# A change to a kernel

A Trainium2 kernel in raw Bass for eight cores. Each change is traced through the code before it is run; then its result is given, and at the end why.

## The inputs

From the reference program:

~~~python
D_MODEL = 1024
BATCH = 1
SEQ = 1024
DEPTH = 2
N_MIXERS = 4
HEAD_DIM = 64
N_HEADS = D_MODEL // HEAD_DIM
D_FF = 4 * D_MODEL
Q_BLOCK = 128
ROPE_THETA = 500000.0
ROT_DIM = HEAD_DIM // 4
RMS_EPS = 1e-6
NEG_INF = -1e30
FORCE_SCORE = 1e9
POOL_WINDOWS = (2, 4, 8, 16)
POOL_GROUP = D_MODEL // len(POOL_WINDOWS)
CONV_WIDTH = 3
NSA_KV_HEADS = 4
NSA_GROUP = N_HEADS // NSA_KV_HEADS
CMP_BLOCK = 32
CMP_STRIDE = 16
SLC_BLOCK = 64
SLC_TOPK = 16
WIN = 512
CMP_HIDDEN = 256
kernel_name = "hybrid_fox_pool_conv_nsa_trunk"
~~~

The reference program's inputs, by name, type and shape, before any split over the cores:

~~~text
x: float32 [1, 1024, 1024]
positions: int32 [1024]
l0_norm_mix: float32 [1024]
l0_fox_w_qkv: float32 [1024, 3072]
l0_fox_w_f: float32 [1024, 16]
l0_fox_b_f: float32 [16]
l0_fox_w_o: float32 [1024, 1024]
l0_norm_mlp: float32 [1024]
l0_mlp_w1: float32 [1024, 4096]
l0_mlp_w2: float32 [4096, 1024]
l1_norm_mix: float32 [1024]
l1_pool_w: float32 [4, 256, 256]
l1_pool_scale: float32 [1024]
l1_norm_mlp: float32 [1024]
l1_mlp_w1: float32 [1024, 4096]
l1_mlp_w2: float32 [4096, 1024]
l2_norm_mix: float32 [1024]
l2_conv_w_in: float32 [1024, 3072]
l2_conv_w: float32 [3, 1024]
l2_conv_w_out: float32 [1024, 1024]
l2_norm_mlp: float32 [1024]
l2_mlp_w1: float32 [1024, 4096]
l2_mlp_w2: float32 [4096, 1024]
l3_norm_mix: float32 [1024]
l3_nsa_w_in: float32 [1024, 2608]
l3_nsa_cmp_pe_k: float32 [32, 64]
l3_nsa_cmp_w1_k: float32 [2048, 256]
l3_nsa_cmp_w2_k: float32 [256, 64]
l3_nsa_cmp_pe_v: float32 [32, 64]
l3_nsa_cmp_w1_v: float32 [2048, 256]
l3_nsa_cmp_w2_v: float32 [256, 64]
l3_nsa_w_o: float32 [1024, 1024]
l3_norm_mlp: float32 [1024]
l3_mlp_w1: float32 [1024, 4096]
l3_mlp_w2: float32 [4096, 1024]
final_norm: float32 [1024]
~~~

## The kernel

This version passes the check below. Parts that the changes do not touch are left out, as marked.

~~~python
from contextlib import ExitStack
import numpy as np
import concourse.bass as bass
from concourse import mybir
F32 = mybir.dt.float32
F32R = mybir.dt.float32r
ACT = mybir.ActivationFunctionType
ALU = mybir.AluOpType
CORES = 8
T = 1024
D = 1024
P = 128
KD = D // P
HEADS = 16
HD = 64
PAIRS = HEADS // 2
FF = 4096
NF = FF // P
WINDOWS = (2, 4, 8, 16)
HALO = max(WINDOWS)
OWN = T // CORES
QN = OWN + HALO
Q2 = 2 * QN
FIRST_Q = T - QN
NT = T // P
HALF = 512
VQ = 256
VG = VQ + HEADS
V0_ORDER = (4, 5, 6, 7, 0, 1, 2, 3)
X_PIECES = [(0, HALF, HALF + 2 * P), (0, HALF + 2 * P, T), (0, 0, HALF)] + [(k, 0, T) for k in range(1, KD)]
FIRST_PIECES = len(X_PIECES) - KD + 1
SCALE = HD ** -0.5
EPS = 1e-6
NEG = -1e30
KB = 1024
ARENA = 206 * KB
RING_A, RING_B = 4, 16
SQ_BUFS = 3
STAT_BEHIND = 0
SPLIT_AHEAD = 14
STAT_AT = 14
O_EARLY = 2
O_AHEAD = 5
O_LAST = 4
GROUP = HALF // P
STACK = (slice(0, HALO), slice(32, 32 + HALO), slice(64, 64 + HALO))
STACKED = STACK[2].stop
GROUPS = NF // GROUP
FIRST_GROUPS = 3
KPAIRS = KD // 2
POOL_AT = 6
POOL_EARLY = 1
POOL_BEFORE_STAT = 2
WINDOWS_AHEAD = 4
FIRST_LIMIT = 8
FIRST_AHEAD = 2
UP1_AHEAD = 15
TAIL_AHEAD = 8
def unit_order():
    order = [("k", 0), ("q", 0)]
    for p in range(PAIRS - 1):
        order += [("q", p + 1), ("k", p + 1)]
        if p in (2, 4):
            order += [("v", p // 2, 0), ("v", p // 2, 1)]
    order += [("v", 3, 0), ("v", 3, 1)]
    order += [("o", j) for j in range(KD)]
    order += [("up0", f) for f in range(NF)]
    for j in range(KD):
        order += [("dn0", j, part) for part in range(NF // KD)]
        if j == POOL_AT:
            order.append(("pool", 0))
    order.append(("pool", 1))
    order += [("up1", c, kk) for kk in range(KPAIRS) for c in range(FIRST_GROUPS)]
# ... lines 74 to 79 left out
UNITS = unit_order()
U = {name: n for n, name in enumerate(UNITS)}
FIRST_B = U["o", 0]
UP1_ORDER = [name for name in UNITS if name[0] == "up1"]
def build(nc, weights, w_vg, x_t, x_own, b_f, gains, pool_scale, key_cols, mask, tri_in, ident_in, band_in, band_halo_in,
          gain_out, out):
    ctx = ExitStack()
    with ctx:
        def sem(name):
            return ctx.enter_context(nc.semaphore(name))
        base = (nc.sbuf_base + 31) // 32 * 32
        ctx.enter_context(nc.sbuf_tensor("arena", [P, ARENA // 4], F32))
        def at(name, shape, dt, off):
            return nc.alloc_sbuf_tensor_at(name, shape, dt, offset=base + off)
        ident = at("ident", [P, P], F32, 0)
        ident_r = at("ident_r", [P, P], F32R, 512)
        ones = at("ones", [P, P], F32, 1024)
# ... lines 97 to 100 left out
        band = at("window_band", [P, len(WINDOWS) * OWN], F32, 4512)
# ... lines 102 to 109 left out
        GT = NT * HEADS
# ... lines 111 to 114 left out
        XG = 16 * KB
        xg = at("x_gain_parts", [P, 2 * KD * T], F32R, XG)
        VK = 80 * KB
# ... lines 118 to 123 left out
        RA = 112 * KB
        LP = 144 * KB
        x_stage = [at(f"x_stage{k}", [P, T], F32, LP + 4 * KB * k) for k in range(KD)]
        vg_raw = at("w_vg_raw", [P, KD * VG], F32, RA)
        vg_lo = at("w_vg_lo", [P, KD * VG], F32R, RA)
        vg_hi = at("w_vg_hi", [P, KD * VG], F32R, RA + 4 * KD * VG)
        mask_f32 = at("mask_f32", [P, 2 * Q2], F32, LP + 33 * KB)
        logit = [at(f"logit{i}", [P, NT * Q2], F32, LP + 9216 * i) for i in range(2)]
        p_lo = [at(f"p_lo{i}", [P, NT * Q2], F32R, LP + 9216 * i) for i in range(2)]
        p_hi = [at(f"p_hi{i}", [P, NT * Q2], F32R, LP + 18432 + 9216 * i) for i in range(2)]
        max_tmp = [at(f"max_tmp{i}", [P, NT * Q2 // 2], F32, LP + 18432 + 9216 * i) for i in range(2)]
        OT = 180 * KB
        o_t = at("attn_out_parts", [P, PAIRS * Q2], F32R, OT)
        HT = 189 * KB
        q_hi = [at(f"q_hi{i}", [P, Q2], F32R, HT + 1152 * i) for i in range(2)]
        q_lo = [at(f"q_lo{i}", [P, Q2], F32R, HT + 2304 + 1152 * i) for i in range(2)]
        SC = HT + 4608
        sum_tmp = at("sum_tmp", [P, NT * Q2 // 2], F32, SC)
        max_all = at("max_all", [P, Q2], F32, SC + 4608)
        rstd_row = at("rstd_row", [P, QN], F32, SC + 5760)
        sum_own = at("sum_own", [P, QN], F32, SC + 6912)
        row_inv = at("row_inv", [P, QN], F32, SC + 7488)
        o_f32 = at("attn_out_f32", [P, QN], F32, SC + 8064)
        q_half = at("q_half", [P, QN], F32, SC + 8640)
        q_f32 = at("q_f32", [P, QN], F32, SC + 9216)
        diag = at("rstd_diagonals", [P, 2 * P], F32, SC)
        h_t = at("h_parts", [P, KD * Q2], F32R, HT)
        g_t = at("pool_in_parts", [P, KD * Q2], F32R, OT)
        hid = at("hidden_parts", [P, NF * Q2], F32R, LP)
        z_hi, z_lo = (at(n, [P, D], F32R, HT + 4 * KB * i) for i, n in enumerate(("pool_z_hi", "pool_z_lo")))
        m_t = at("mlp1_in_parts", [P, KD * 2 * OWN], F32R, LP)
        band_hi, band_lo = (at(n, [P, len(WINDOWS) * OWN], F32R, LP + 8 * KB + 2 * KB * i) for i, n in enumerate(
            ("window_band_hi", "window_band_lo")))
        band_stack = at("window_band_halo_parts", [STACKED, len(WINDOWS) * HALO], F32R, LP + 12 * KB)
        hid1 = [at(f"hidden_parts_1_{i}", [P, GROUP * 2 * OWN], F32R, LP + 18 * KB + 4 * KB * i) for i in range(3)]
        gain_row = at("gain_row", [P, D], F32, LP + 32 * KB)
        hid_nat = [at(f"hidden_nat{i}", [P, HALF], F32, OT + 2 * KB * i) for i in range(3)]
        x_nat = at("x_nat", [P, D], F32, HT)
        y_nat = at("y_nat", [P, D], F32, HT + 4 * KB)
        S2 = 198 * KB
        half_sb = [at(f"half_sb{i}", [P, 2 * QN], F32, S2 + 1152 * i) for i in range(2)]
        act_sb = [at(f"act_sb{i}", [P, 2 * QN], F32, S2 + 2304 + 1152 * i) for i in range(3)]
        both_sb = at("down_halves", [P, 2 * QN], F32, S2)
        z_stack = [at(f"pool_z_halo_parts{g}", [STACKED, 2 * P], F32R, off) for g, off in enumerate(
            (S2 + 1152, S2 + 3200, S2 + 6400, 1536))]
        y_sq = at("y_squares", [P, HALF], F32, S2)
        st_row = at("rstd_own_row", [P, QN], F32, S2 + 5760)
        st_ms = at("own_mean_square", [P, QN], F32, 1536)
        def ring_slot(n, off):
            return (at(f"w_raw{n}", [P, 1024], F32, off), at(f"w_lo{n}", [P, 1024], F32R, off),
                    at(f"w_hi{n}", [P, 1024], F32R, off + 4 * KB))
# ... lines 175 to 179 left out
        slot_q0 = ring_slot("q0", LP + 18432)
        def slot_of(u):
            if u == 1:
                return slot_q0
            return ring_a[(u + RING_A - 1) % RING_A] if u < FIRST_B else ring_b[(u - FIRST_B) % RING_B]
        ps = ctx.enter_context(nc.psum_tensor("acc", [P, 8 * HALF], F32))
        def bank(b, n=HALF):
            return ps[:, b * HALF:b * HALF + n]
        ident_s, mask_s, gains_s, bf_s, tri_s = (sem(n) for n in ("ident_in", "mask_in", "gains_in", "bf_in", "tri_in"))
        keys_s, pscale_s, band_s, band_halo_s, xr_s, gout_s = (sem(n) for n in (
            "keys_in", "pscale_in", "band_in", "band_halo_in", "residual_in", "gain_row_in"))
        x_in = [sem(f"x_in{i}") for i in range(len(X_PIECES))]
        vg_in = [sem(f"w_vg_in{i}") for i in range(KD)]
        vg_hi_done, vg_lo_done = sem("w_vg_hi"), sem("w_vg_lo")
        w_in_a = [sem(f"w_in_a{i}") for i in range(RING_A)]
        w_in_b = [sem(f"w_in_b{i}") for i in range(RING_B)]
        w_hi, w_lo, dn0_used, up1_used, dn1_used = (sem(n) for n in ("w_hi", "w_lo", "dn0_used", "up1_used", "dn1_used"))
        consts_ready, q_zeroed, e_zeroed = sem("consts_ready"), sem("q_zeroed"), sem("e_zeroed")
        xg_hi, xg_lo, sq_done, sq_added = sem("xg_hi"), sem("xg_lo"), sem("sq_done"), sem("sq_added")
        stat_full, ms_done, rt_done, newton, rstd_done = (sem(n) for n in ("stat_full", "ms_done", "rt_done", "newton",
                                                                            "rstd_done"))
        diag_done, row_full, row_done = sem("diag_done"), sem("row_full"), sem("row_done")
        gate_step, gate_act = sem("gate_step"), sem("gate_act")
        col_full, ncol_done = sem("col_full"), sem("ncol_done")
        proj_full = sem("proj_full")
        v_hi_done, v_lo_done = sem("v_hi_done"), sem("v_lo_done")
        scale_done, k_hi_done, k_lo_done = sem("scale_done"), sem("k_hi_done"), sem("k_lo_done")
        q_half_done, q_step, q_hi_done, q_lo_done = (sem(n) for n in ("q_half_done", "q_step", "q_hi_done", "q_lo_done"))
        s_full, s_used = sem("s_full"), sem("s_used")
        max_step, max_done, sub_done, exp_done = sem("max_step"), sem("max_done"), sem("sub_done"), sem("exp_done")
        p_hi_done, p_lo_done = sem("p_hi_done"), sem("p_lo_done")
        sum_step, sum_full, sum_packed, inv_done = sem("sum_step"), sem("sum_full"), sem("sum_packed"), sem("inv_done")
        pv_full, o_done, o_hi_done, o_lo_done = sem("pv_full"), sem("o_done"), sem("o_hi_done"), sem("o_lo_done")
        o_full, dn0_full, z_full = sem("o_full"), sem("dn0_full"), sem("z_full")
        x1_step, x2_step, x3_done = sem("x1_step"), sem("x2_step"), sem("x3_done")
        h_hi, h_lo, g_hi, g_lo, m_hi, m_lo = (sem(n) for n in ("h_hi", "h_lo", "g_hi", "g_lo", "m_hi", "m_lo"))
        sq1_step, sq2_done, sq2_added, sq3_done = (sem(n) for n in ("sq1_step", "sq2_done", "sq2_added", "sq3_done"))
# ... lines 217 to 221 left out
        z_hi_done, z_lo_done, z_twice_done, band_hi_done, band_lo_done, pooled = (sem(n) for n in (
            "z_hi_done", "z_lo_done", "z_twice_done", "band_hi_done", "band_lo_done", "pooled"))
# ... lines 224 to 235 left out
        PROJ = {name: n for n, name in enumerate(proj)}
        K1_BANK, COL_BANK = 3, 7
        LATER_V_BANKS = (4, 5, 0, 1, 2, 3, 4, 5)
        V_PAIR = {1: 2, 2: 4, 3: PAIRS - 1}
# ... lines 240 to 247 left out
        def proj_bank(n):
            return proj_banks[n]
        PV_BANKS = [6] * (PAIRS - 1) + [4]
        O_BANKS, DN0_BANKS = tuple(range(KD)), (6, 7)
        O_STAT_BANK, DN0_STAT_BANKS, POOL_STAT_BANK = 7, (4, 5), 5
        def z_psum(g):
            return bank(g)[:, 0:2 * P], bank(g)[0:HALO, 2 * P:4 * P]
        def pooled_psum(j):
            return bank(4 + j % 4, P)
        BAND_HALVES = [slice(i * 2 * OWN, (i + 1) * 2 * OWN) for i in range(2)]
        SS = VG + 16
        def xr_cols(j, first=0):
            return slice(j * QN + first, (j + 1) * QN)
        def tokens3(a, n, j0, j1, c0, c1):
            return a[:, :].rearrange("p (k n) -> p k n", n=n)[:, j0:j1, c0:c1]
        def up_banks(i):
            v = ps[:, 2 * (i % 3) * HALF:(2 * (i % 3) + 2) * HALF].rearrange("p (b n) -> p b n", n=HALF)
            return v[:, :, 0:QN], v[:, :, QN:Q2]
# ... lines 266 to 303 left out
        LIMIT = split_limits()
        @block.sync
        def _(sp):
            def load_unit(u):
                if u < FIRST_B:
                    if u >= RING_A:
                        sp.wait_ge(*used(u - RING_A))
                    elif u == 1:
                        sp.wait_ge(sq_done, KD - 1)
                        sp.wait_ge(xg_lo, FIRST_PIECES + KD - 2)
                    elif u:
                        sp.wait_ge(proj_full, NT)
                    s = w_in_a[(u + RING_A - 1) % RING_A]
                else:
                    b = u - FIRST_B
                    if b < 2:
                        sp.wait_ge(*used(u - RING_A))
                    elif b == 2:
                        sp.wait_ge(row_done, 1)
                    elif b == 3:
                        sp.wait_ge(s_full, NT * PAIRS)
                    elif b < RING_B - 2:
                        sp.wait_ge(proj_full, len(proj))
                    elif b < RING_B:
                        sp.wait_ge(pv_full, PAIRS)
                    else:
                        sp.wait_ge(*used(u - RING_B))
                    s = w_in_b[b % RING_B]
                sp.dma_start(slot_of(u)[0][:, :], weights[u]).then_inc(s, 16)
            for n, (k, c0, c1) in enumerate(X_PIECES):
                sp.dma_start(x_stage[k][:, c0:c1], x_t[k][:, c0:c1]).then_inc(x_in[n], 16)
                if k:
                    c = slice(k * VG, (k + 1) * VG)
                    sp.dma_start(vg_raw[:, c], w_vg[k]).then_inc(vg_in[k], 16)
            load_unit(0)
            sp.dma_start(ident[:, :], ident_in).then_inc(ident_s, 16)
            sp.dma_start(mask_f32[:, :], mask).then_inc(mask_s, 16)
            sp.dma_start(bf_sb[:, :], b_f.to_broadcast([P, HEADS])).then_inc(bf_s, 16)
            sp.dma_start(keys_sb[:, :], key_cols).then_inc(keys_s, 16)
            sp.dma_start(tri[:, :], tri_in).then_inc(tri_s, 16)
            sp.dma_start(pscale_sb[:, :], pool_scale).then_inc(pscale_s, 16)
            sp.dma_start(band[:, :], band_in).then_inc(band_s, 16)
            sp.dma_start(band_halo[:, :], band_halo_in).then_inc(band_halo_s, 16)
            for u in range(1, RING_A):
                load_unit(u)
            for u in range(RING_A, len(UNITS)):
                load_unit(u)
                if u == RING_A + 1:
                    sp.wait_ge(ncol_done, 1)
                    sp.dma_start(xr[:, :], x_own).then_inc(xr_s, 16)
                if u == U["up1", FIRST_GROUPS, 0]:
                    sp.wait_ge(dn0_full, KD)
                    sp.dma_start(gain_row[:, :], gain_out.to_broadcast([P, D])).then_inc(gout_s, 16)
            for i in range(2):
                sp.wait_ge(y_done[i], 1)
                sp.dma_start(out[:, i * HALF:(i + 1) * HALF], y_nat[:, i * HALF:(i + 1) * HALF]).then_inc(y_out[i], 16)
            for i in range(2):
                sp.wait_ge(y_out[i], 16)
        @block.gpsimd
        def _(gp):
            gp.memset(ones[:, :], 1.0).then_inc(consts_ready, 1)
            for i in range(2):
                gp.memset(q_hi[i][:, :].bitcast(F32), 0.0).then_inc(q_zeroed, 1)
                gp.memset(q_lo[i][:, :].bitcast(F32), 0.0).then_inc(q_zeroed, 1)
            gp.memset(gate_e[:, 0:HEADS], 0.0).then_inc(e_zeroed, 1)
            for p in range(PAIRS):
                gp.wait_ge(max_step, 3 * p + 3)
                gp.partition_all_reduce(max_all[:, :], max_tmp[p % 2][:, 0:Q2], P, bass.bass_isa.ReduceOp.max).then_inc(max_done, 1)
            n = KD * QN
            gp.wait_ge(x1_step, 2 * KD)
            gp.wait_ge(up_full, 4)
            gp.tensor_tensor(sq_r[:, :], xr[:, :], xr[:, :], ALU.mult).then_inc(sq1_step, 1)
            for step in range(3):
                n //= 2
                gp.wait_ge(sq1_step, step + 1)
                gp.tensor_tensor(sq_r[:, 0:n], sq_r[:, 0:n], sq_r[:, n:2 * n], ALU.add).then_inc(sq1_step, 1)
            gp.wait_ge(hid_lo, NF // 2)
            gp.wait_ge(inv1_step, 2)
            for g in range(len(WINDOWS)):
                gp.memset(z_stack[g][:, :].bitcast(F32), 0.0).then_inc(stacks_zeroed, 1)
            for j in range(1, KD - 1):
                if j == 1:
                    gp.wait_ge(sq2_done, 1)
                else:
                    gp.wait_ge(sq2_added, j - 1)
                gp.wait_ge(sq2_done, j + 1)
                gp.tensor_tensor(sq_r[:, 0:QN], sq_r[:, 0:QN], sq_r[:, j * QN:(j + 1) * QN], ALU.add).then_inc(sq2_added, 1)
            gp.wait_ge(dn0_full, KD)
            gp.memset(band_stack[:, :].bitcast(F32), 0.0).then_inc(stacks_zeroed, 1)
        def split_wait(eng, u):
            if u < FIRST_B:
                eng.wait_ge(w_in_a[(u + RING_A - 1) % RING_A], 16 * (u // RING_A + 1))
            else:
                b = u - FIRST_B
                eng.wait_ge(w_in_b[b % RING_B], 16 * (b // RING_B + 1))
        @block.scalar
        def _(act):
            split_at = [0]
            def split_until(n):
                for u in range(split_at[0], min(n, len(UNITS))):
                    raw, _, hi = slot_of(u)
                    split_wait(act, u)
                    act.activation(hi[:, :], raw[:, :], ACT.Copy).then_inc(w_hi, 1)
                    split_at[0] = u + 1
            def root(i, n, ms, rt):
                act.wait_ge(ms_done, i + 1)
                act.activation(rt[:, 0:n], ms[:, 0:n], ACT.Sqrt).then_inc(rt_done, 1)
            def v_part(q, t):
                n = PROJ["v", q, t]
                act.wait_ge(proj_full, n + 1)
                if q == 0:
                    act.wait_ge(gate_step, 1 if t >= 4 else 2)
                elif t == 0:
                    act.wait_ge(pv_full, 2 * q)
                act.activation(v_hi[:, t * VQ:(t + 1) * VQ], bank(proj_bank(n), VQ), ACT.Copy,
                               scale=rstd_col[:, t:t + 1]).then_inc(v_hi_done, 1)
            def k_part(p, c):
                n = PROJ["k", p, c]
                act.wait_ge(proj_full, n + 1)
                act.activation(k_hi[:, c * HALF:(c + 1) * HALF], bank(proj_bank(n)), ACT.Copy).then_inc(k_hi_done, 1)
            def q_halves(p):
                n = PROJ["q", p]
                act.wait_ge(proj_full, n + 1)
                if p:
                    act.wait_ge(q_step, 2 * p - 1)
                act.activation(q_half[:, :], ps[:, proj_bank(n) * HALF + QN:proj_bank(n) * HALF + Q2], ACT.Copy).then_inc(q_half_done, 1)
            def q_high(p):
                act.wait_ge(q_step, 2 * p + 2)
                if p == 0:
                    act.wait_ge(q_zeroed, 4)
                for half in range(2):
                    r = slice(half * HD, (half + 1) * HD)
                    act.activation(q_hi[p % 2][r, half * QN:(half + 1) * QN], q_f32[r, :], ACT.Copy).then_inc(q_hi_done, 1)
            act.dma_start(gain_sb[:, :], gains).then_inc(gains_s, 16)
            act.dma_start(vg_raw[:, 0:VG], w_vg[0]).then_inc(vg_in[0], 16)
            act.wait_ge(consts_ready, 1)
            act.activation(fin[:, 6:7], ones[:, 0:1], ACT.Sqrt).then_inc(consts_ready, 1)
            act.wait_ge(gains_s, 16)
            for n, (k, c0, c1) in enumerate(X_PIECES):
                act.wait_ge(x_in[n], 16)
                act.activation(xg[:, k * T + c0:k * T + c1], x_stage[k][:, c0:c1], ACT.Copy, scale=gain_sb[:, k:k + 1]).then_inc(xg_hi, 1)
                if n == 0 or k:
                    c = slice(k * VG, (k + 1) * VG)
                    act.wait_ge(vg_in[k], 16)
                    act.activation(vg_hi[:, c], vg_raw[:, c], ACT.Copy).then_inc(vg_hi_done, 1)
                if n < FIRST_PIECES - 1:
                    continue
# ... lines 451 to 476 left out
            def logits(p, t):
                s = NT * p + t
                act.wait_ge(s_full, s + 1)
                for half in range(2):
                    c0 = (s % 4) * HALF + half * QN
                    act.activation(logit[p % 2][:, t * Q2 + half * QN:t * Q2 + (half + 1) * QN], ps[:, c0:c0 + QN], ACT.Identity,
                                   bias=ncol[:, t * HEADS + 2 * p + half:t * HEADS + 2 * p + half + 1],
                                   scale=key_scale[:, t:t + 1]).then_inc(s_used, 1)
            def pack_sums(pair):
                act.wait_ge(sum_full, pair + 1)
                if pair:
                    act.wait_ge(inv_done, pair)
                for half in range(2):
                    r = slice(half * HD, (half + 1) * HD)
                    act.activation(sum_own[r, :], bank(7)[r, half * QN:(half + 1) * QN], ACT.Copy).then_inc(sum_packed, 1)
            def attn_out(pair):
                act.wait_ge(o_done, 2 * pair + 2)
                act.activation(o_t[:, pair * Q2:pair * Q2 + QN], o_f32[:, :], ACT.Copy).then_inc(o_hi_done, 1)
            def probs(p, h):
                act.wait_ge(sub_done, 2 * p + h + 1)
                c = slice(h * NT * Q2 // 2, (h + 1) * NT * Q2 // 2)
                act.activation(logit[p % 2][:, c], logit[p % 2][:, c], ACT.Exp).then_inc(exp_done, 1)
            def prob_part(p, h):
                c = slice(h * NT * Q2 // 2, (h + 1) * NT * Q2 // 2)
                act.wait_ge(exp_done, 2 * p + h + 1)
                act.activation(p_hi[p % 2][:, c], logit[p % 2][:, c], ACT.Copy).then_inc(p_hi_done, 1)
# ... lines 503 to 512 left out
            q_halves(1)
            act.activation(fin[:, 6:7], ones[:, 0:1], ACT.Exp).then_inc(consts_ready, 1)
            q_high(1)
            split_until(7)
# ... lines 517 to 578 left out
            def hid_part(i):
                act.wait_ge(up_sq, i + 1)
                act.activation(tokens3(hid, Q2, 2 * i, 2 * i + 2, 0, QN), act_sb[i % 3][:, :].rearrange("p (b n) -> p b n", n=QN),
                               ACT.Copy).then_inc(hid_hi, 1)
            act.activation(fin[:, 6:7], ones[:, 0:1], ACT.Sqrt).then_inc(consts_ready, 1)
            for i in range(NF // 2):
                a = act_sb[i % 3]
# ... lines 586 to 598 left out
            def z_part(g):
                act.wait_ge(z_full, g + 1)
                act.wait_ge(stacks_zeroed, len(WINDOWS))
                own, halo = z_psum(g)
                act.activation(z_stack[g][STACK[0], :], halo, ACT.Copy).then_inc(z_hi_done, 1)
                act.activation(z_hi[:, g * 2 * P:(g + 1) * 2 * P], own, ACT.Copy).then_inc(z_hi_done, 1)
                act.wait_ge(z_hi_done, 2 * g + 1)
                act.activation(z_stack[g][STACK[2], :], z_stack[g][STACK[0], :].bitcast(F32), ACT.Copy).then_inc(z_twice_done, 1)
# ... lines 607 to 618 left out
            act.wait_ge(rstd_done, 2)
            act.wait_ge(band_s, 16)
            act.wait_ge(band_halo_s, 16)
            for c in BAND_HALVES:
                act.activation(band_hi[:, c], band[:, c], ACT.Copy, scale=pool_rstd[:, 0:1]).then_inc(band_hi_done, 1)
                if c.start == 0:
                    act.wait_ge(stacks_zeroed, len(WINDOWS) + 1)
# ... lines 626 to 636 left out
            for b in range(2):
                act.wait_ge(nat_full, b + 1)
                act.activation(x_nat[:, b * HALF:(b + 1) * HALF], bank(4 + b), ACT.Copy).then_inc(nat_done, 1)
            def positive(c):
                act.wait_ge(up1_used, UP1_ORDER.index(("up1", c, KPAIRS - 1)) + 1)
                if c >= 3:
                    act.wait_ge(turned, c - 2)
                act.activation(hid_nat[c % 3][:, :], bank(c % 4), ACT.Relu).then_inc(relu1, 1)
                act.wait_ge(relu1, c + 1)
                act.activation(hid_nat[c % 3][:, :], hid_nat[c % 3][:, :], ACT.Square).then_inc(sq1, 1)
            def hid1_part(c):
                act.wait_ge(turned, c + 1)
                if c >= 3:
                    act.wait_ge(dn1_used, GROUP * (c - 2))
                act.activation(tokens3(hid1[c % 3], 2 * OWN, 0, GROUP, 0, OWN), bank(4 + c % 2).rearrange("p (i n) -> p i n", n=OWN),
                               ACT.Copy).then_inc(hid1_hi, 1)
# ... lines 653 to 662 left out
            for b in range(2):
                act.wait_ge(y_sum, b + 1)
                act.activation(y_sq[:, :], y_nat[:, b * HALF:(b + 1) * HALF], ACT.Square, accum_out=fin[:, b:b + 1]).then_inc(ss_done, 1)
                if b == 0:
                    act.wait_ge(ss_done, 1)
# ... lines 668 to 670 left out
            act.wait_ge(y_gain, 1)
            act.activation(y_nat[:, 0:HALF], y_nat[:, 0:HALF], ACT.Copy, scale=fin[:, 6:7]).then_inc(y_done[0], 1)
        @block.vector
        def _(dve):
            split_at = [0]
            def split_until(n):
                for u in range(split_at[0], min(n, len(UNITS))):
                    raw, lo, hi = slot_of(u)
                    dve.wait_ge(w_hi, u + 1)
                    dve.tensor_tensor(lo[:, :], raw[:, :], hi[:, :].bitcast(F32), ALU.subtract).then_inc(w_lo, 1)
                    split_at[0] = u + 1
            def rstd(i, full, src, n, ms, rt, r0, nw, dst):
                dve.wait_ge(*full)
                dve.tensor_scalar(ms[:, 0:n], src, 1.0 / D, EPS, ALU.mult, ALU.add).then_inc(ms_done, 1)
                dve.wait_ge(rt_done, i + 1)
                dve.reciprocal(r0[:, 0:n], rt[:, 0:n]).then_inc(newton, 1)
# ... lines 687 to 694 left out
            def v_part(q, t):
                dve.wait_ge(v_hi_done, NT * q + (V0_ORDER.index(t) if q == 0 else t) + 1)
                c = slice(t * VQ, (t + 1) * VQ)
                dve.scalar_tensor_tensor(v_lo[:, c], bank(proj_bank(PROJ["v", q, t]), VQ), rstd_col[:, t:t + 1],
                                         v_hi[:, c].bitcast(F32), ALU.mult, ALU.subtract).then_inc(v_lo_done, 1)
            def k_part(p, c):
                dve.wait_ge(k_hi_done, 2 * p + c + 1)
                cols = slice(c * HALF, (c + 1) * HALF)
                dve.tensor_tensor(k_lo[:, cols], bank(proj_bank(PROJ["k", p, c])), k_hi[:, cols].bitcast(F32),
                                  ALU.subtract).then_inc(k_lo_done, 1)
            def q_scaled(p):
                dve.wait_ge(q_half_done, p + 1)
                dve.tensor_tensor(q_f32[:, :], bank(proj_bank(PROJ["q", p]), QN), q_half[:, :], ALU.add).then_inc(q_step, 1)
                dve.wait_ge(q_step, 2 * p + 1)
                if p == 0:
                    dve.wait_ge(row_done, 1)
                dve.tensor_tensor(q_f32[:, :], q_f32[:, :], rstd_row[:, :], ALU.mult).then_inc(q_step, 1)
            def q_low(p):
                for half in range(2):
                    r, c = slice(half * HD, (half + 1) * HD), slice(half * QN, (half + 1) * QN)
                    dve.wait_ge(q_hi_done, 2 * p + half + 1)
                    dve.tensor_tensor(q_lo[p % 2][r, c], q_f32[r, :], q_hi[p % 2][r, c].bitcast(F32), ALU.subtract).then_inc(q_lo_done, 1)
            def squares_sum(k):
                if k >= 2:
                    dve.wait_ge(sq_added, k - 1)
                dve.wait_ge(sq_done, k + 1)
                dve.tensor_tensor(sq_sum[:, :], (sq_x[0] if k == 1 else sq_sum)[:, :], sq_x[k % SQ_BUFS][:, :], ALU.add).then_inc(sq_added, 1)
            for n, (k, c0, c1) in enumerate(X_PIECES):
                dve.wait_ge(xg_hi, n + 1)
                dve.scalar_tensor_tensor(xg[:, (KD + k) * T + c0:(KD + k) * T + c1], x_stage[k][:, c0:c1], gain_sb[:, k:k + 1],
                                         xg[:, k * T + c0:k * T + c1].bitcast(F32), ALU.mult, ALU.subtract).then_inc(xg_lo, 1)
                if n == 0 or k:
                    c = slice(k * VG, (k + 1) * VG)
                    dve.wait_ge(vg_hi_done, k + 1)
                    dve.tensor_tensor(vg_lo[:, c], vg_raw[:, c], vg_hi[:, c].bitcast(F32), ALU.subtract).then_inc(vg_lo_done, 1)
                if k >= 2:
                    squares_sum(k - 1)
# ... lines 732 to 738 left out
            def gate_rows(t0, t1):
                dve.tensor_tensor(g3(gate_z)[:, t0:t1], ps[:, :].rearrange("p (t n) -> p t n", n=HALF)[:, t0:t1, VQ:VG],
                                  rstd_col[:, t0:t1].unsqueeze(2).broadcast_to([P, t1 - t0, HEADS]), ALU.mult).then_inc(gate_step, 1)
# ... lines 742 to 781 left out
            def inverse_sums(p):
                dve.wait_ge(sum_packed, 2 * p + 2)
                dve.reciprocal(row_inv[:, :], sum_own[:, :]).then_inc(inv_done, 1)
            def attn_out(p):
                dve.wait_ge(inv_done, p + 1)
                dve.wait_ge(pv_full, p + 1)
                if p:
                    dve.wait_ge(o_lo_done, p)
                for half in range(2):
                    r, c = slice(half * HD, (half + 1) * HD), slice(half * QN, (half + 1) * QN)
                    dve.tensor_tensor(o_f32[r, :], bank(PV_BANKS[p])[r, c], row_inv[r, :], ALU.mult).then_inc(o_done, 1)
            def attn_part(p):
                dve.wait_ge(o_hi_done, p + 1)
                dve.tensor_tensor(o_t[:, p * Q2 + QN:(p + 1) * Q2], o_f32[:, :], o_t[:, p * Q2:p * Q2 + QN].bitcast(F32),
                                  ALU.subtract).then_inc(o_lo_done, 1)
            def maximum(p):
                n = NT * Q2
                dve.wait_ge(s_used, 2 * NT * (p + 1))
                for step in range(3):
                    n //= 2
                    if step:
                        dve.wait_ge(max_step, 3 * p + step)
                    a = logit[p % 2] if step == 0 else max_tmp[p % 2]
                    dve.tensor_tensor(max_tmp[p % 2][:, 0:n], a[:, 0:n], a[:, n:2 * n], ALU.max).then_inc(max_step, 1)
            def shifted(p, h):
                dve.wait_ge(max_done, p + 1)
                v = logit[p % 2][:, :].rearrange("p (t n) -> p t n", n=Q2)[:, h * NT // 2:(h + 1) * NT // 2, :]
                dve.tensor_tensor(v, v, max_all[:, :].unsqueeze(1).broadcast_to([P, NT // 2, Q2]),
                                  ALU.subtract).then_inc(sub_done, 1)
            def sums(p):
                n = NT * Q2
                dve.wait_ge(exp_done, 2 * p + 2)
                if p:
                    dve.wait_ge(sum_full, p)
                for step in range(3):
                    n //= 2
                    if step:
                        dve.wait_ge(sum_step, 3 * p + step)
                    a = logit[p % 2] if step == 0 else sum_tmp
                    dve.tensor_tensor(sum_tmp[:, 0:n], a[:, 0:n], a[:, n:2 * n], ALU.add).then_inc(sum_step, 1)
            def prob_part(p, h):
                c = slice(h * NT * Q2 // 2, (h + 1) * NT * Q2 // 2)
                dve.wait_ge(p_hi_done, 2 * p + h + 1)
                dve.tensor_tensor(p_lo[p % 2][:, c], logit[p % 2][:, c], p_hi[p % 2][:, c].bitcast(F32), ALU.subtract).then_inc(p_lo_done, 1)
# ... lines 826 to 904 left out
            def hid_part(i):
                dve.wait_ge(hid_hi, i + 1)
                dve.tensor_tensor(tokens3(hid, Q2, 2 * i, 2 * i + 2, QN, Q2), act_sb[i % 3][:, :].rearrange("p (b n) -> p b n", n=QN),
                                  tokens3(hid, Q2, 2 * i, 2 * i + 2, 0, QN).bitcast(F32), ALU.subtract).then_inc(hid_lo, 1)
# ... lines 909 to 924 left out
            def z_part(g):
                own, halo = z_psum(g)
                c = slice(g * 2 * P, (g + 1) * 2 * P)
                dve.wait_ge(z_hi_done, 2 * g + 2)
                dve.tensor_tensor(z_lo[:, c], own, z_hi[:, c].bitcast(F32), ALU.subtract).then_inc(z_lo_done, 1)
                dve.tensor_tensor(z_stack[g][STACK[1], :], halo, z_stack[g][STACK[0], :].bitcast(F32), ALU.subtract).then_inc(z_lo_done, 1)
# ... lines 931 to 950 left out
            for i, c in enumerate(BAND_HALVES):
                dve.wait_ge(band_hi_done, 1 if i == 0 else 4)
                dve.scalar_tensor_tensor(band_lo[:, c], band[:, c], pool_rstd[:, 0:1], band_hi[:, c].bitcast(F32), ALU.mult,
                                         ALU.subtract).then_inc(band_lo_done, 1)
# ... lines 955 to 958 left out
            def m_part(j):
                dve.wait_ge(m_hi, j + 1)
                dve.scalar_tensor_tensor(m_t[:, j * 2 * OWN + OWN:(j + 1) * 2 * OWN], xr[:, xr_cols(j, HALO)],
                                         gain_sb[:, 3 * KD + j:3 * KD + j + 1], m_t[:, j * 2 * OWN:j * 2 * OWN + OWN].bitcast(F32),
                                         ALU.mult, ALU.subtract).then_inc(m_lo, 1)
# ... lines 964 to 974 left out
            def hid1_part(c):
                dve.wait_ge(hid1_hi, c + 1)
                h = hid1[c % 3]
                dve.tensor_tensor(tokens3(h, 2 * OWN, 0, GROUP, OWN, 2 * OWN), bank(4 + c % 2).rearrange("p (i n) -> p i n", n=OWN),
                                  tokens3(h, 2 * OWN, 0, GROUP, 0, OWN).bitcast(F32), ALU.subtract).then_inc(hid1_lo, 1)
# ... lines 980 to 1018 left out
        def _(pe):
            xg_hi_t = lambda k, c0, n: xg[:, k * T + c0:k * T + c0 + n]
            xg_lo_t = lambda k, c0, n: xg[:, (KD + k) * T + c0:(KD + k) * T + c0 + n]
            def bank_free(n):
# ... lines 1023 to 1031 left out
                name = proj[max(m for m in range(n) if proj_bank(m) == proj_bank(n))]
                pe.wait_ge(*{"v": lambda: (v_lo_done, NT * name[1] + (V0_ORDER.index(name[2]) if name[1] == 0 else name[2]) + 1),
                             "k": lambda: (k_lo_done, 2 * name[1] + name[2] + 1),
                             "q": lambda: (q_step, 2 * name[1] + 1)}[name[0]]())
# ... lines 1036 to 1050 left out
            def values(q, t):
                for k in range(KD):
                    value_step(q, t, k)
# ... lines 1054 to 1067 left out
            def keys(p, c):
                for k in range(KD):
                    key_step(p, c, k)
# ... lines 1071 to 1087 left out
            def sums(p):
                pe.wait_ge(sum_step, 3 * p + 3)
                if p:
                    pe.wait_ge(sum_packed, 2 * p)
                pe.matmul(bank(7, Q2), ones[:, :], sum_tmp[:, 0:Q2], start=True, stop=True).then_inc(sum_full, 1)
            def scores(p):
                pe.wait_ge(q_lo_done, 2 * p + 2)
                for t in range(NT):
# ... lines 1096 to 1113 left out
                    if p < PAIRS - 1:
                        key_step(p + 1, 0, t)
                    else:
                        for k in (t % 4 * 2, t % 4 * 2 + 1):
                            value_step(3, t // 4, k)
            def weighted_values(p):
                if PV_BANKS[p] in PV_BANKS[:p]:
                    pe.wait_ge(o_done, 2 * p)
                out_v = bank(PV_BANKS[p], Q2)
                for t in range(NT):
                    pe.wait_ge(v_lo_done, NT * (p // 2) + t + 1 if p > 1 else NT)
                    if t % 4 == 0:
                        pe.wait_ge(p_lo_done, 2 * p + t // 4 + 1)
                    v, q = slice(t * VQ + p % 2 * P, t * VQ + (p % 2 + 1) * P), slice(t * Q2, (t + 1) * Q2)
                    pe.matmul(out_v, v_hi[:, v], p_hi[p % 2][:, q], start=(t == 0), stop=False)
                    pe.matmul(out_v, v_lo[:, v], p_hi[p % 2][:, q], start=False, stop=False)
                    mm = pe.matmul(out_v, v_hi[:, v], p_lo[p % 2][:, q], start=False, stop=(t == NT - 1))
                mm.then_inc(pv_full, 1)
            def token_step(dst, w, lo, hi, src, k, first, last):
                wide = lambda: pe.matmul(dst[:, 0:Q2], hi[:, w], src[:, k * Q2:(k + 1) * Q2], start=first, stop=last)
                if first:
                    wide()
                mm = pe.matmul(dst[:, 0:QN], lo[:, w], src[:, k * Q2:k * Q2 + QN], start=False, stop=False)
                return mm if first else wide()
            pe.wait_ge(consts_ready, 1)
            for n, (_, c0, c1) in enumerate(X_PIECES[:FIRST_PIECES]):
                tiles = range(c0 // P, c1 // P)
                pe.wait_ge(vg_hi_done, 1)
                pe.wait_ge(xg_hi, n + 1)
                for t in tiles:
                    pe.matmul(bank(t, VG), xg_hi_t(0, t * P, P), vg_hi[:, 0:VG], start=True, stop=False)
                pe.wait_ge(xg_lo, n + 1)
                for t in tiles:
                    pe.matmul(bank(t, VG), xg_lo_t(0, t * P, P), vg_hi[:, 0:VG], start=False, stop=False)
                pe.wait_ge(vg_lo_done, 1)
                for t in tiles:
                    pe.matmul(bank(t, VG), xg_hi_t(0, t * P, P), vg_lo[:, 0:VG], start=False, stop=False)
            for k in range(1, KD):
                pe.wait_ge(vg_lo_done, k + 1)
                c = slice(k * VG, (k + 1) * VG)
                pe.wait_ge(xg_lo, FIRST_PIECES + k)
                for t in V0_ORDER:
                    pe.matmul(bank(t, VG), xg_hi_t(k, t * P, P), vg_hi[:, c], start=False, stop=False)
                    pe.matmul(bank(t, VG), xg_lo_t(k, t * P, P), vg_hi[:, c], start=False, stop=False)
                    mm = pe.matmul(bank(t, VG), xg_hi_t(k, t * P, P), vg_lo[:, c], start=False, stop=(k == KD - 1))
                    if k == KD - 1:
                        mm.then_inc(proj_full, 1)
                        if t == V0_ORDER[STAT_BEHIND]:
                            pe.wait_ge(sq_added, KD - 1)
                            for n in range(NT):
                                mm = pe.matmul(bank(V0_ORDER[0])[:, SS + n:SS + n + 1], sq_sum[:, n * P:(n + 1) * P], ones[:, 0:1],
                                               start=True, stop=True)
                            mm.then_inc(stat_full, 1)
            keys(0, 0)
            pe.wait_ge(diag_done, 1)
            pe.wait_ge(v_lo_done, V0_ORDER.index(6) + 1)
            pe.matmul(bank(6, 2 * P), ones[:, :], diag[:, :], start=True, stop=True).then_inc(row_full, 1)
            queries(0)
            keys(0, 1)
# ... lines 1173 to 1175 left out
            pe.matmul(bank(COL_BANK, GT), tri[:, :], gate_a[:, :], start=True, stop=False)
            pe.matmul(bank(COL_BANK, GT), ones[:, :], gate_e[:, :], start=False, stop=True).then_inc(col_full, 1)
            pe.wait_ge(consts_ready, 4)
            for p in range(PAIRS):
# ... lines 1180 to 1198 left out
            def attn_product(j, k):
                u = U["o", j]
                _, lo, hi = slot_of(u)
                if k == 0:
                    pe.wait_ge(w_lo, u + 1)
                if j == 0 or k == PAIRS - 1:
                    pe.wait_ge(o_lo_done, k + 1)
                mm = token_step(bank(O_BANKS[j]), slice(k * P, (k + 1) * P), lo, hi, o_t, k, k == 0, k == PAIRS - 1)
                if k == PAIRS - 1:
                    mm.then_inc(o_full, 1)
# ... lines 1209 to 1232 left out
            for f in range(2, NF):
                for k in range(KD):
                    up(f, k)
                if f == STAT_AT:
                    pe.wait_ge(sq1_step, 4)
                    pe.matmul(bank(O_STAT_BANK, QN), ones[:, :], sq_r[:, 0:QN], start=True, stop=True).then_inc(o_stat, 1)
            def pool_product(g):
                u = U["pool", g // 2]
# ... lines 1241 to 1253 left out
            def pool_windows(j):
                g = j // 2
                out_p = pooled_psum(j)
                halo_p = out_p[:, 0:HALO]
                own, halo = slice(g * OWN, (g + 1) * OWN), slice(g * HALO, (g + 1) * HALO)
                z, zh = slice(j * P, (j + 1) * P), slice(j % 2 * P, (j % 2 + 1) * P)
                pe.wait_ge(z_lo_done, 2 * g + 2)
                pe.wait_ge(z_twice_done, g + 1)
                pe.wait_ge(band_hi_done, 3)
                pe.wait_ge(band_lo_done, 2 if g < 2 else 3)
                if j >= 4:
                    pe.wait_ge(x3_done, j - 3)
                pe.matmul(out_p, z_hi[:, z], band_hi[:, own], start=True, stop=False)
                pe.matmul(halo_p, z_stack[g][:, zh], band_stack[:, halo], start=False, stop=False)
                pe.matmul(out_p, z_hi[:, z], band_lo[:, own], start=False, stop=False)
                pe.matmul(out_p, z_lo[:, z], band_hi[:, own], start=False, stop=True).then_inc(pooled, 1)
            pe.wait_ge(inv1_step, 1)
            for j in range(KD):
                if j >= 2:
                    pe.wait_ge(x2_step, 3 * (j - 2) + 1)
                for part in range(NF // KD):
# ... lines 1275 to 1277 left out
                    for kk in range(KD):
# ... lines 1279 to 1281 left out
                        mm = token_step(bank(DN0_BANKS[j % 2]), slice(kk * P, (kk + 1) * P), lo, hi, hid, k, k == 0, k == NF - 1)
                    mm.then_inc(*((dn0_used, 1) if part < NF // KD - 1 else (dn0_full, 1)))
                if j == POOL_AT:
                    for g in range(POOL_EARLY):
                        pool_product(g)
            def stat(first, last, start):
                for i, c in enumerate((HALO, 0)):
                    mm = pe.matmul(bank(DN0_STAT_BANKS[i], 1), sq_r[:, first + c:first + c + P], ones[:, 0:1], start=start, stop=last)
                mm.then_inc(dn0_stat, 1)
# ... lines 1291 to 1312 left out
            def turn(c):
                pe.wait_ge(sq1, c + 1)
                if c >= 2:
                    pe.wait_ge(hid1_lo, c - 1)
                else:
                    pe.wait_ge(nat_done, c + 1)
                if c == 1:
                    pe.wait_ge(inv3_step, 1)
                for i in range(GROUP):
                    mm = pe.transpose(bank(4 + c % 2)[:, i * P:(i + 1) * P], hid_nat[c % 3][:, i * P:(i + 1) * P], ident[:, :])
                mm.then_inc(turned, 1)
            def down(c):
                last = c == GROUPS - 1
                for n, (i, b) in enumerate([(i, b) for b in range(2) for i in range(GROUP)] if last else
                                           [(i, b) for i in range(GROUP) for b in range(2)]):
                    f = c * GROUP + i
                    u = U["dn1", f]
                    _, lo, hi = slot_of(u)
                    if n == 0:
                        pe.wait_ge(hid1_lo, c + 1)
                    if b == 0:
                        pe.wait_ge(w_lo, u + 1)
                    h_hi_t, h_lo_t = (hid1[c % 3][:, (2 * i + part) * OWN:(2 * i + part + 1) * OWN] for part in range(2))
                    cols = slice(b * HALF, (b + 1) * HALF)
                    pe.matmul(bank(6 + b), h_hi_t, hi[:, cols], start=(f == 0), stop=False)
                    pe.matmul(bank(6 + b), h_lo_t, hi[:, cols], start=False, stop=False)
                    mm = pe.matmul(bank(6 + b), h_hi_t, lo[:, cols], start=False, stop=(f == NF - 1))
                    if f == NF - 1:
                        mm.then_inc(dn_full, 1)
                    elif b and not last:
                        mm.then_inc(dn1_used, 1)
            for j in range(KD + WINDOWS_AHEAD):
                if j < KD:
                    pool_windows(j)
                if j >= WINDOWS_AHEAD:
                    k = j - WINDOWS_AHEAD
                    pe.wait_ge(m_lo, k + 1)
                    for c in range(FIRST_GROUPS):
                        if k == 0:
                            pe.wait_ge(z_lo_done, 2 * c + 2)
                        up_group(c, k)
            pe.wait_ge(rstd_done, 2)
            for j in range(KD):
                mm = pe.transpose(bank(4 + j // 4)[:, j % 4 * P:(j % 4 + 1) * P], xr[:, xr_cols(j, HALO)], ident[:, :])
                if j % 4 == 3:
                    mm.then_inc(nat_full, 1)
            for c in range(FIRST_GROUPS, GROUPS):
                for k in range(KD):
                    up_group(c, k)
                if c == FIRST_GROUPS:
                    pe.wait_ge(nat_done, 2)
                    pe.wait_ge(sq3_done, KD)
                    for k in range(KD):
                        mm = pe.matmul(bank(POOL_STAT_BANK, 1), sq_r[:, k * OWN:(k + 1) * OWN], ones[:, 0:1], start=(k == 0),
                                       stop=(k == KD - 1))
                    mm.then_inc(pool_stat, 1)
# ... lines 1369 to 1384 left out
    band = np.stack([np.where((s <= t) & (s > t - w), 1.0 / np.minimum(token + 1, w), 0) - (s == t) for w in WINDOWS], 1)
    band = (band * there[FIRST_Q:, None, None]).astype(np.float32)
# ... lines 1387 to 1390 left out
def weight_units(w_qkv, w_o, w1_0, w2_0, w_pool, w1_1, w2_1):
    def tiles(w, c0, n):
        return w.reshape(-1, P, w.shape[1])[:, :, c0:c0 + n].transpose(1, 0, 2).reshape(P, -1)
    cut = {
# ... lines 1395 to 1405 left out
def kernel(**inputs):
# ... lines 1407 to 1421 left out
    for core in range(CORES):
# ... lines 1423 to 1434 left out
    args = [nc.dram_tensor(f"in_{n}", cores[0][n].shape, F32, kind="ExternalInput").ap() for n in names]
    args.append(nc.dram_tensor("out", (OWN, D), F32, kind="ExternalOutput").ap())
# ... lines 1437 to 1440 left out
~~~

## The check

Each version is built for the chip and then run in the instruction-level simulator with its race detector on. The run must end, and the outputs must be finite and agree with the reference within bounds. A version can fail by a data race, a semaphore race, a deadlock, NaN or inf, wrong values, a read of memory that it has not written, or a refusal by the build. The simulator fills memory that was never written with NaN and refuses most reads of bytes that still belong to an earlier tile.

## Change 1, to the kernel above

~~~diff
--- before.py
+++ after.py
@@ -52,6 +52,7 @@
 POOL_EARLY = 1
 POOL_BEFORE_STAT = 2
 WINDOWS_AHEAD = 4
+IDLE_FIRST, IDLE_PIECE, IDLE_ROW, IDLE_POOL = 4, 1, 4, 2
 FIRST_LIMIT = 8
 FIRST_AHEAD = 2
 UP1_AHEAD = 15
@@ -147,6 +148,7 @@
         q_half = at("q_half", [P, QN], F32, SC + 8640)
         q_f32 = at("q_f32", [P, QN], F32, SC + 9216)
         diag = at("rstd_diagonals", [P, 2 * P], F32, SC)
+        idle_in = at("idle_operand", [P, HALF], F32, SC + 1024)
         h_t = at("h_parts", [P, KD * Q2], F32R, HT)
         g_t = at("pool_in_parts", [P, KD * Q2], F32R, OT)
         hid = at("hidden_parts", [P, NF * Q2], F32R, LP)
@@ -195,6 +197,7 @@
         w_in_b = [sem(f"w_in_b{i}") for i in range(RING_B)]
         w_hi, w_lo, dn0_used, up1_used, dn1_used = (sem(n) for n in ("w_hi", "w_lo", "dn0_used", "up1_used", "dn1_used"))
         consts_ready, q_zeroed, e_zeroed = sem("consts_ready"), sem("q_zeroed"), sem("e_zeroed")
+        idle_ready = sem("idle_ready")
         xg_hi, xg_lo, sq_done, sq_added = sem("xg_hi"), sem("xg_lo"), sem("sq_done"), sem("sq_added")
         stat_full, ms_done, rt_done, newton, rstd_done = (sem(n) for n in ("stat_full", "ms_done", "rt_done", "newton",
                                                                             "rstd_done"))
@@ -362,6 +365,7 @@
         @block.gpsimd
         def _(gp):
             gp.memset(ones[:, :], 1.0).then_inc(consts_ready, 1)
+            gp.memset(idle_in[:, :], 1.0).then_inc(idle_ready, 1)
             for i in range(2):
                 gp.memset(q_hi[i][:, :].bitcast(F32), 0.0).then_inc(q_zeroed, 1)
                 gp.memset(q_lo[i][:, :].bitcast(F32), 0.0).then_inc(q_zeroed, 1)
@@ -1135,19 +1139,33 @@
                     wide()
                 mm = pe.matmul(dst[:, 0:QN], lo[:, w], src[:, k * Q2:k * Q2 + QN], start=False, stop=False)
                 return mm if first else wide()
+            def idle(b, n, src, c0=0):
+                for _ in range(n):
+                    pe.matmul(ps[:, b * HALF + c0:(b + 1) * HALF], ones[:, :], src[:, c0:HALF], start=True, stop=True)
             pe.wait_ge(consts_ready, 1)
+            pe.wait_ge(idle_ready, 1)
+            idle(3, IDLE_FIRST, idle_in)
             for n, (_, c0, c1) in enumerate(X_PIECES[:FIRST_PIECES]):
-                tiles = range(c0 // P, c1 // P)
-                pe.wait_ge(vg_hi_done, 1)
-                pe.wait_ge(xg_hi, n + 1)
-                for t in tiles:
-                    pe.matmul(bank(t, VG), xg_hi_t(0, t * P, P), vg_hi[:, 0:VG], start=True, stop=False)
-                pe.wait_ge(xg_lo, n + 1)
-                for t in tiles:
-                    pe.matmul(bank(t, VG), xg_lo_t(0, t * P, P), vg_hi[:, 0:VG], start=False, stop=False)
-                pe.wait_ge(vg_lo_done, 1)
-                for t in tiles:
-                    pe.matmul(bank(t, VG), xg_hi_t(0, t * P, P), vg_lo[:, 0:VG], start=False, stop=False)
+                def first_row(tiles):
+                    pe.wait_ge(vg_hi_done, 1)
+                    pe.wait_ge(xg_hi, n + 1)
+                    for t in tiles:
+                        pe.matmul(bank(t, VG), xg_hi_t(0, t * P, P), vg_hi[:, 0:VG], start=True, stop=False)
+                    pe.wait_ge(xg_lo, n + 1)
+                    for t in tiles:
+                        pe.matmul(bank(t, VG), xg_lo_t(0, t * P, P), vg_hi[:, 0:VG], start=False, stop=False)
+                    pe.wait_ge(vg_lo_done, 1)
+                    for t in tiles:
+                        pe.matmul(bank(t, VG), xg_hi_t(0, t * P, P), vg_lo[:, 0:VG], start=False, stop=False)
+                if n == 1:
+                    first_row(range(c0 // P, c1 // P))
+                    idle(3, IDLE_PIECE, idle_in)
+                elif n == FIRST_PIECES - 1:
+                    first_row(range(c0 // P, c1 // P - 1))
+                    idle(3, IDLE_ROW, idle_in)
+                    first_row([c1 // P - 1])
+                else:
+                    first_row(range(c0 // P, c1 // P))
             for k in range(1, KD):
                 pe.wait_ge(vg_lo_done, k + 1)
                 c = slice(k * VG, (k + 1) * VG)
@@ -1342,8 +1360,13 @@
                     elif b and not last:
                         mm.then_inc(dn1_used, 1)
             for j in range(KD + WINDOWS_AHEAD):
+                if j == 0:
+                    pe.wait_ge(band_s, 16)
+                    idle(7, IDLE_POOL, band)
                 if j < KD:
                     pool_windows(j)
+                if j == WINDOWS_AHEAD:
+                    idle(7, IDLE_POOL * 2, band, HALF // 2)
                 if j >= WINDOWS_AHEAD:
                     k = j - WINDOWS_AHEAD
                     pe.wait_ge(m_lo, k + 1)
~~~

### Trace

1. The diff in order.
   - Constants: `IDLE_FIRST, IDLE_PIECE, IDLE_ROW, IDLE_POOL = 4, 1, 4, 2`.
   - New SBUF name `idle_in`, [P, 512] F32 at `SC + 1024`.
   - New semaphore `idle_ready`.
   - GpSimd: a memset of `idle_in` after the one of `ones`.
   - PE: helper `idle`, a full-array matmul with `start=True, stop=True`.
   - PE: four idles into bank 3 before the first row. The first-row code becomes `first_row(tiles)`, with an idle after piece 1 and four before the last tile of piece 2.
   - PE: in the window loop, a `band_s` wait and two idles into all of bank 7 at j=0. At j=4, after `pool_windows(4)`, four idles go into bank 7, columns 256 to 511.

2. Bytes of `idle_in`. HT = 193536 and SC = 198144, so it covers 199168 to 201216. The arena ends at 210944, so it fits. `diag` covers 198144 to 199168 and ends exactly where `idle_in` starts. `max_all` starts at SC+4608. `x_stage` ends at 176 KB and `mask_f32` at about 179.3 KB. The memsets of `q_hi`/`q_lo` end at SC. Among the early printed buffers only `sum_tmp` shares bytes. Placements of `sq_x`, `sq_sum`, `ring_a` and `ring_b` are left out, so nothing is concluded about them.

3. Can `sum_tmp` be written while an idle still reads `idle_in`? The DVE's `sums(0)` waits `exp_done`, which follows `sub_done`, `max_done`, `max_step`, `s_used` and `s_full`. `s_full` comes from PE score matmuls issued long after the idles. The Trainium skill's TensorE page says matmuls start and complete in program order. The reads are therefore over. `h_t` later covers HT to HT+9216, which includes these bytes, but it is written after attention.

4. First read of `idle_in`: the memset increments `idle_ready` to 1 and PE does `pe.wait_ge(idle_ready, 1)`. `ones` is covered by `consts_ready` at 1. That value can only come from the first memset, because the ACT increment itself follows a wait for 1. `idle_ready` has one increment and one waiter. GpSimd writes SBUF only, and the memset does not wait on anything.

5. Legality: stationary [128, 128] F32, moving [128, 512] F32, output 512 fp32 columns, exactly one bank. With c0=256, output `7*512+256 : 8*512` and `src[:, 256:512]` both have 256 columns. `band` is [P, 4*128] = [P, 512] F32, so `src[:, c0:HALF]` stays inside it.

6. Bank 3 and the first row. `X_PIECES` starts with (512, 768), (768, 1024), (0, 512), and `FIRST_PIECES` = 10 − 8 + 1 = 3.
   - Before the loop: idles write bank 3.
   - n=0: tiles 4, 5.
   - n=1: tiles 6, 7, then one idle into bank 3. Tile 3 has not started.
   - n=2: tiles 0, 1, 2, then four idles into bank 3, then `first_row([3])`, whose first matmul has `start=True`.

   Does any idle clear an open group's bits? Bank 3 has none until tile 3 starts, and that start overwrites columns 0 to 271. Columns 272 to 511 keep finite idle values. The statistic goes to `bank(V0_ORDER[0])`, bank 4, so it is untouched.

7. Do the waits survive the refactor? `first_row` keeps `vg_hi_done`, `xg_hi` n+1, `xg_lo` n+1 and `vg_lo_done`. The second call at n=2 repeats waits already met. All eight tiles get their three products for k=0. The closure reads `n` within the same iteration. No reader of bank 3 exists before `proj_full`, so idle writes there meet no other engine.

8. First idle into bank 7, j=0. `band_s` receives a single DMA increment of 16, and PE waits for all 16, so `band` has landed. Bank 7 last held the first MLP's down result, since `DN0_BANKS = (6, 7)` and j=7 uses bank 7. Has its reader finished? `pool_windows(6)` waits `z_lo_done` 8, so the fourth pool product must be issued before this loop; none is printed inside it. With 256 channels per group, its input comes from residual tiles 6 and 7. Tile 7 is formed from bank 7. The waits themselves sit in left-out `pool_product` and lines 1291 to 1312. The data flow points to an evacuated bank, though the printed lines do not prove it.

9. Bank 7 between j=0 and j=4. `pooled_psum(j)` is `bank(4 + j % 4, P)`: j=0 gives bank 4, j=1 bank 5, j=2 bank 6, j=3 bank 7, j=4 bank 4 again. So `pool_windows(3)` leaves a live result in bank 7, columns 0 to 127, and signals `pooled` at 4. Its first matmul has `start=True`, so the j=0 idles leave nothing in it.

10. Values at j=4. The idles write columns 256 to 511 with `start=True`. This clears bits over the whole bank, but the j=3 group is closed, and the PSUM page says that clearing leaves data alone. Columns 0 to 127 keep their sums. The result is not corrupted by the write itself.

11. Order at j=4: who still reads bank 7? The consumer of pooled j=3 must wait for the fourth `pooled`, then signal `x3_done` as its fourth increment. Its lines are left out. PE waits only `if j >= 4: pe.wait_ge(x3_done, j - 3)`, which at j=4 means `x3_done` ≥ 1. That is the consumer of j=0, bank 4. The wait for j=3's consumer is `x3_done` ≥ 4, met only in `pool_windows(7)`. The idles at j=4 come directly after `pool_windows(4)`, with no wait of their own.

12. Could another wait close it? `pool_windows(4)` adds `z_lo_done` 6, `z_twice_done` 3, `band_hi_done` 3 and `band_lo_done` 3. The z waits concern banks 0 to 3, and the band waits concern SBUF preparation. None implies that pooled j=3 was read. `m_lo` for k=0 is waited only after the idles, and for tile 0. So PE may write bank 7 while the consumer reads columns 0 to 127 of the same bank on the same partitions.

13. Are disjoint columns enough? The PSUM page states that a TensorE write and a ScalarE or VectorE read on one bank and quadrant collide even at disjoint columns, so guarding must be by bank. The output covers all 128 partitions, so every quadrant is shared. The original reuses bank 7 only in `pool_windows(7)`, after `x3_done` 4. The column choice avoids overlapping bytes, not the bank.

14. Deadlock check: the added waits are on a GpSimd memset and an early DMA issued without dependence on this loop. The idles add no increments, so counts of `pooled`, `x3_done` and `nat_full` are unchanged. The second MLP later starts bank 7 with `start=(f == 0)`, so idle values there do not enter the output.

15. Weighing. Early idles, operands, waits and values hold on the printed lines. The j=0 use of bank 7 rests on unseen waits that the data flow makes likely. The j=4 idles share bank 7 with the pending read of pooled j=3 and have no ordering against it. The expected failure is a PSUM bank conflict. The remaining doubt is whether the check treats disjoint columns as a conflict; if only bytes were compared, the version would probably pass.

Verdict before the run: it fails with a data race (chance of passing: 34 in 100).

### Result

The version failed with a data race.

~~~text
PsumBankConflict: PSUM bank conflict (core 0): DVE READ(acc) and the earlier PE WRITE(acc) both use PSUM bank 7, partitions 0-31, and nothing orders them: the earlier instruction is PE instruction #2939 and engine DVE is only synchronized with PE instructions through #2931.
Prior Instruction I-6345 :  PE Matmult out=[dt.float32@acc_set+3840:[[4096, 128], [1, 256]]] in=[dt.float32@window_band_56_set+256:[[512, 128], [1, 256]], dt.float32@ones_51_set:[[128, 128], [1, 128]]] start_tensor_calc=True stop_tensor_calc=True tile_size=(128, 128) tile_position=(0, 0) 
Current Instruction I-2743 : DVE TensorScalarPtr wait:S[pooled]>=4 out=[dt.float32@residual_63_set+448:[[1152, 128], [1, 128]]] in=[dt.float32@acc_set+3584:[[4096, 128], [1, 128]], dt.float32@pool_scale_54_set+3:[[8, 128], [1, 1]], dt.float32@residual_63_set+448:[[1152, 128], [1, 128]]] op0=AluOpType.mult reverse0=False op1=AluOpType.add reverse1=False apply_transpose=False is_tensor_scalar_addr=False is_scalar_tensor_tensor=True is_tensor_tensor_scan=False negate_second_output=False  update:S[x3_done]++1
~~~

## Trying a fix

Steps 11 to 13 found this fault: PE #2939 is the last j=4 idle, four past `pool_windows(4)`'s four matmuls, which follow #2931, pooled j=3. The DVE read waits only `pooled` >= 4. Bank 0 needs no added wait: `z_lo_done` >= 6 proves its z readers finished.

~~~diff
--- before.py
+++ after.py
@@ -1367,5 +1367,5 @@
                     pool_windows(j)
                 if j == WINDOWS_AHEAD:
-                    idle(7, IDLE_POOL * 2, band, HALF // 2)
+                    idle(0, IDLE_POOL * 2, band, HALF // 2)
                 if j >= WINDOWS_AHEAD:
                     k = j - WINDOWS_AHEAD
~~~

`pool_windows(4)` already waited for the ACT and DVE readers of z in bank 0, and the next user is likely `up_group(0, 0)`, later in PE order, which must start a new group over the old z values. No count, wait or byte of SBUF changes. The left-out start flag of `up_group` and the unproved j=0 use of bank 7 are the remaining risks; the run got past the j=0 idles without a report, so the second looks small. Chance of passing: 90 in 100.

The patched version passed the check.

The run confirms that bank 0 frees the j=4 idles from the pending read; the patched version was not run on a chip. The patch cures the fault with no added wait and keeps all four idles at 256 columns each. The start flag of `up_group` was a guess at left-out lines, which the passing values support. The j=0 use of bank 7 met no report, though its waits are not printed.

## Why change 1 failed

The deciding rule, from the Trainium skill's PSUM page, counts the bank and the 32-partition quadrant, not the columns. By that page a chip is harmed if the accesses overlap: `PSUM_COLLISION`, status 1004, and wrong data in the read. Before the change, the bank's next write after `pool_windows(3)` was in `pool_windows(7)`, which first waits for `x3_done` 4.

The trace in hindsight. The forecast was right, by the right cause. Step 11 decided it, and step 13 supplied the bank rule.

Step 13 is false in "reuses bank 7 only in `pool_windows(7)`": `down` also writes it, as `bank(6 + b)` with b=1. That does not touch the finding.

The result settles step 15's doubt: disjoint columns do count as a conflict. It also confirms the consumer that step 11 inferred from left-out lines: it is on DVE.

Step 8 rested on data flow and unseen waits in `pool_product`. The j=0 idles on bank 7 remain in the patched version, which passed the check.

To carry over. When a filler matmul is added to a PSUM bank, find the results that it held and check that the PE has already waited for a count that proves their ScalarE and VectorE reads finished, be it the reader's own or one that follows it; choosing other columns of the same bank and partitions gives no protection.
